# A change to a kernel

A Trainium2 kernel in raw Bass. Each change is traced through the code before it is run; then its result is given, and at the end why.

## The inputs

From the reference program:

~~~python
D_MODEL = 2048
BATCH = 1
SEQ = 512
DEPTH = 1
D_MIX = D_MODEL
NSA_HEADS = 8
NSA_KV_HEADS = 2
NSA_GROUP = NSA_HEADS // NSA_KV_HEADS
NSA_HEAD_DIM = 128
NSA_WIDTH = NSA_HEADS * NSA_HEAD_DIM
NSA_KV_WIDTH = NSA_KV_HEADS * NSA_HEAD_DIM
CMP_BLOCK = 32
CMP_STRIDE = 16
SLC_BLOCK = 64
SLC_TOP_N = 16
WINDOW = 512
SLC_QBLK = 64
WIN_QBLK = 128
RWKV_WIDTH = D_MIX - NSA_WIDTH
RWKV_HEAD_DIM = 64
RWKV_HEADS = RWKV_WIDTH // RWKV_HEAD_DIM
DECAY_LORA = 64
AAA_LORA = 64
SHIFT_COLS = 3 * RWKV_WIDTH + DECAY_LORA + AAA_LORA
NUM_BUCKETS = 32
MAX_DISTANCE = 1024
NORM_EPS = 1e-6
RWKV_GN_EPS = 64e-5
COL_Q = NSA_WIDTH
COL_KV = 6 * NSA_KV_WIDTH
COL_GATE = 3 * NSA_HEADS
COL_ZA = NSA_WIDTH
COL_ZB = RWKV_WIDTH
IN_COLS = COL_Q + COL_KV + COL_GATE + COL_ZA + SHIFT_COLS + COL_ZB
DEPTH_2 = 2
CHUNK = 64
Q_BLOCK = 128
N_MIXERS = 2
EPS = 1e-6
A_HEADS = 16
A_NOPE = 128
A_ROPE = 64
A_QK = A_NOPE + A_ROPE
A_V = 128
A_Q_LORA = 512
A_KV_LORA = 512
A_WIDTH = A_HEADS * A_V
def setup_inputs(seed=0):
    out = dict(first_inputs(seed))
    for name, value in second_inputs(seed + 1).items():
        if name != "x":
            out[name + "_2"] = value
    return out
def setup_inputs(seed=0):
    import zlib
    import numpy as np
    out = dict(_drawn_inputs(seed))
    spreads = {}
    factors = {'cmp_pos_k': 8.0,
     'rwkv_ln_b': 3.672,
     'a_norm_2': 8.0,
     'a_q_norm_2': 8.0,
     'a_kv_norm_2': 8.0,
     'a_q_gain_2': 8.0,
     'a_k_gain_2': 8.0,
     'b_norm_2': 4.89,
     'b_q_gain_2': 8.0,
     'b_k_gain_2': 8.0,
     'b_lambda_q2_2': 36.07,
     'b_lambda_k2_2': 9.693,
     'b_subln_2': 178.058,
     'b_lambda_q1_2': 2.824,
     'b_lambda_k1_2': 5.071}
    for name, (base, spread) in spreads.items():
        noise = np.random.default_rng([zlib.crc32(name.encode()), seed]).standard_normal(out[name].shape)
        drawn = base * np.exp(spread * noise) if base else spread * noise
        out[name] = __import__('jax').numpy.asarray(drawn.astype(out[name].dtype))
    for name, factor in factors.items():
        out[name] = (out[name] * factor).astype(out[name].dtype)
    return out
~~~

## The kernel

This version passes the check below. Parts that the changes do not touch are left out, as marked.

~~~python
from contextlib import ExitStack, contextmanager
import numpy as np
import concourse.bass as bass
from concourse import mybir
F32 = mybir.dt.float32
F32R = mybir.dt.float32r
I32 = mybir.dt.int32
ALU = mybir.AluOpType
ACT = mybir.ActivationFunctionType
AX = mybir.AxisListType.X
P = 128
T = 512
# ... lines 13 to 444 left out
    def matmuls(self, pe, n, bank, xh, xl, k0, start, stop, part=None, parts=2):
# ... lines 446 to 483 left out
    def tokens(self, pe, n, bank, blocks, xh, xl, k0, start=True, stop=True):
# ... lines 485 to 495 left out
def layer1_tiles(st, w):
# ... lines 497 to 502 left out
    for kc, vc in ((KS0, VS0), (KW0, VW0)):
        order += [("keys", kc + g, (kc + g) * P) for g in range(2)] + [("values", vc + g, (vc + g) * P) for g in range(2)]
# ... lines 505 to 540 left out
def nsa(k, st, tiles, ntile, res_out):
# ... lines 542 to 561 left out
    Z, EV, S = room.tiles(2), room.tiles(2), room.tiles(3)
# ... lines 563 to 607 left out
    with k.block() as block:
# ... lines 609 to 685 left out
        def _(pe):
# ... lines 687 to 755 left out
            def values(v):
                h, br = divmod(v, 3)
                O, g = B[4 + h % 2], h // HG
                pe.wait_ge(s_pt, 4 * v + 4)
                if br == 0 and h >= 2:
                    pe.wait_ge(s_out, h - 1)
                if br < 2:
                    for kb in range(TB):
                        last = mm(O[:, kb * P:T], VT[:, br, g, kb, :], PT[br][:, kb, kb * P:T], start=(br == 0 and kb == 0), stop=False)
                else:
                    last = mm(O[:, :], VC[:, g * HD:(g + 1) * HD], PTC, start=False, stop=True)
                last.then_inc(s_pv, 1)
# ... lines 768 to 781 left out
            for n in range(NALL):
# ... lines 783 to 787 left out
                if n and n % NI in ((0, 5, 9) if n < NALL - NI else (0, 4, 8)):
                    values(n // 4 - 1)
            values(3 * NH - 1)
# ... lines 791 to 855 left out
        def _(dve):
            V = nc.vector
            TTn, STT, TS = V.tensor_tensor, V.scalar_tensor_tensor, V.tensor_scalar
            def evac(t):
# ... lines 860 to 867 left out
                elif kind == "values":
# ... lines 869 to 1011 left out
    def wait(self, eng, i, *steps):
        for s in steps if i >= 0 else ():
            e, name = s.split(".")
            eng.wait_ge(self.sem[e], i * self.n[e] + self.order[e][name])
# ... lines 1016 to 1019 left out
def rwkv(k, st, tiles, first, OU):
# ... lines 1021 to 1059 left out
    N = Marks(k, "rwkvp",
              pe=["zw", "za", "ss", "rk", "tV", "tB", "tK", "tA", "bs"],
# ... lines 1062 to 1064 left out
    S = Marks(k, "rwkvs",
              pool=[f"lot{l}" for l in levels],
              pe=[f"{x}{h}{l}" for l in levels[:-1] for x in "xt" for h in halves] + ["uv"] + [f"{x}{h}{NL - 1}" for x in "xt" for h in halves] + ["pt0", "pt1", "gt", "h", "y", "q"] + [f"s{c}" for c in range(1, NCH - 1)] + ["yf"],
              act=[f"xc{h}{l}" for l in levels for h in halves] + ["uvc", "ptc0", "ptc1"],
              dve=[f"{x}{h}{l}" for l in levels[:-1] for h in halves for x in ("ta", "tb")] + [f"tb{h}{NL - 1}" for h in halves] + ["gti0", "gti1", "hb0", "hb1"] + [f"su{c}" for c in range(1, 4)] + ["qt0", "qt1"] + [f"su{c}" for c in range(4, NCH - 1)])
# ... lines 1070 to 1115 left out
    with k.block() as block:
# ... lines 1117 to 1197 left out
        def _(pe):
# ... lines 1199 to 1259 left out
            def key_roots(i):
# ... lines 1261 to 1264 left out
                N.did(last, "pe", "rk")
# ... lines 1266 to 1644 left out
        def _(dve):
# ... lines 1646 to 1682 left out
            def unit_keys(i):
                N.wait(dve, i, "pe.rk")
# ... lines 1685 to 2117 left out
def latent(k, st, units, res_out):
# ... lines 2119 to 2165 left out
    N = Marks(k, "mlap",
              pe=["k0", "k1", "kt0", "kt1", "rk0", "rk1", "qr", "qn0", "qn1", "qns"],
              act=["sk0", "sk1", "lnk", "rootk", "kh0", "kh1", "krh", "sqr", "sq0", "sq1", "lnq", "rootq"],
              pool=["kl0", "kl1", "krl", "sa0", "sa1"],
              dve=["ck0", "ck1", "meank", "dg0", "dg1", "kg0", "kr0", "kg1", "kr1", "qg", "cqh0", "cq0", "cqh1", "cq1", "meanq", "rq"])
    W = Marks(k, "mlar", dve=["sws", "qc", "qa"], act=["sw", "qrh"], pool=["qrl"])
    V_ = Marks(k, "mlav", pe=["a", "b"], act=["a", "b"])
    S = Marks(k, "mlas", pe=[f"s{u}" for u in steps], dve=[f"{x}{u}{e}" for u in steps for e in heads for x in "bm"], act=[f"x{u}{e}" for u in steps for e in heads])
# ... lines 2174 to 2206 left out
    with k.block() as block:
# ... lines 2208 to 2281 left out
        def _(pe):
            mm = nc.tensor.matmul
            ident = C("ident")
            def key(i, e):
                if i:
                    N.wait(pe, i - 1, f"dve.cq{1 - e}", f"act.sq{1 - e}")
# ... lines 2288 to 2306 left out
            def key_factors(i, e):
# ... lines 2308 to 2312 left out
                N.did(last, "pe", f"rk{e}")
# ... lines 2314 to 2316 left out
            def query(i, e):
# ... lines 2318 to 2321 left out
                N.did(st.features(pe, QNU[i], FB[1 - e][:, :], e * P, CH_, CL, 0), "pe", f"qn{e}")
# ... lines 2323 to 2327 left out
            def value(i, j):
                if i + 1 < NP:
                    N.wait(pe, i + 1, f"dve.ck{j}")
                else:
                    N.wait(pe, i, f"dve.cq{1 - j}", f"act.sq{1 - j}")
# ... lines 2333 to 2362 left out
            def values(i, j):
                R.wait(pe, i, f"act.c{2 * j + 1}1")
                V_.wait(pe, i, "act.b")
                if j:
                    O.wait(pe, i, "dve.o0")
                else:
                    O.wait(pe, i - 1, "dve.o1")
                for e in heads:
                    for b in range(TB):
                        last = mm(OB[:, half(e)], VT[:, b, blk(e)], PT[:, e, b, :], start=(b == 0), stop=(b == TB - 1))
                O.did(last, "pe", f"v{j}")
# ... lines 2374 to 2394 left out
                    last.then_inc(h_turn, 1)
                    pe.wait_ge(h_lo, c + 1)
                for h in halves:
                    st.pair(pe, (AU[0, h], AU[1, h]), TBK, k.XHT, k.XLT, 8 * h, h == 0, h == 1, ready)
            def tile(t):
                if t >= 4:
                    pe.wait_ge(a_evac, t - 3 if t < 6 else t - 1)
                for h in halves:
                    st.matmuls(pe, AU[t, h], bank_of(t), k.XHT, k.XLT, 8 * h, h == 0, h == 1)
                    if t == 2 and h == 0:
                        pe.wait_ge(h_rec, 2)
                        for b in steps:
                            last = nc.tensor.transpose(OB[:, blk(b)], RSA[:, blk(b)], ident)
                        last.then_inc(h_spread, 1)
                    if t in (6, 10) and h == 0:
                        latent_factors((6, 10).index(t))
                    if t == 14 and h == 0:
                        keys_turned(0, 0)
                    if t == 15 and h == 0:
                        key_factors(0, 0)
                        key_factors(0, 1)
            def latent_sums(x):
                pe.wait_ge(a_sum, 4 * x + 4)
                for b in steps:
                    last = mm(SB[x][:, b:b + 1], RN[:, blk(b)], C("ones", 0, 1), start=True, stop=True)
                last.then_inc(a_col, 1)
            def latent_factors(x):
                pe.wait_ge(a_rec, 2 * x + 2)
                for b in steps:
                    last = nc.tensor.transpose(SB[x][:, blk(b)], RN[:, blk(b)], ident)
                last.then_inc(a_spread, 1)
            def rotary_key():
                pe.wait_ge(kp_q, 1)
                for tb in steps:
                    last = mm(MB[:, tb:tb + 1], SQ[:, 2, blk(tb)], C("cmask", 0, 1), start=True, stop=True)
                last.then_inc(kp_m, 1)
            after = {5: [lambda: latent_sums(0)], 9: [lambda: latent_sums(1)]}
            after.update({11: [rotary_key], 13: [lambda: key(0, 0), lambda: key(0, 1)], 14: [lambda: keys_turned(0, 1)],
                          15: [lambda: rotary(0), lambda: query(0, 0)],
                          16: [lambda: query(0, 1)], 17: [lambda: query_sums(0, 0), lambda: query_sums(0, 1)],
                          AT - 1: [lambda: scores(0, 0)]})
            first_tiles()
            for t in range(2, AT):
                tile(t)
                for f in after.get(t, ()):
                    f()
            for i in range(NP):
                q = i + 1
                more = q < NP
                if more:
                    key(q, 0)
                else:
                    out_unit(0, 1)
                scores(i, 1)
                if more:
                    key(q, 1)
                    keys_turned(q, 0)
                turned(i, 0)
                if not more:
                    value(i, 0)
                scores(i, 2)
                if more:
                    keys_turned(q, 1)
                    value(i, 0)
                turned(i, 1)
                value(i, 1)
                scores(i, 3)
                if more:
                    for e in heads:
                        key_factors(q, e)
                else:
                    out_unit(1, 1)
                values(i, 0)
                if more:
                    rotary(q)
                turned(i, 2)
                if more:
                    query(q, 0)
                else:
                    out_unit(2, 1)
# ... lines 2475 to 2482 stand in the diff
            values(NP - 1, 1)
            for n in (1, 2):
                out_unit(n, 0, 0)
            for n in range(3):
                out_unit(n, 0, 1)
            for n in range(3, KT):
                out_unit(n, 1)
                out_unit(n, 0)
            S.wait(pe, NP - 1, "dve.b31")
            pe.wait_ge(o_lo, 8)
            st.matmuls(pe, OU[KT - 1, 0] + 1, SB[0], NHI, NLO, 0, True, False)
        @block.scalar
        def _(act):
            A = nc.scalar.activation
            def key_square(i, e):
                N.wait(act, i, f"pe.kt{e}")
                N.wait(act, i - 1, "pe.qns", "dve.meank")
                for tb in steps:
                    last = A(SQ[:, e, blk(tb)], MB[:, blk(tb)], ACT.Square, accum_out=KS[:, e * TB + tb:e * TB + tb + 1])
                N.did(last, "act", f"sk{e}")
            def rotary_square(i):
                N.wait(act, i, "dve.qg")
# ... lines 2505 to 2511 stand in the diff
                S.wait(act, i - 1, "pe.s3")
                N.did(A(KNH[e], KF[:, e, :], ACT.Copy), "act", f"kh{e}")
            def swapped(x, e):
                r = 64 * e
                A(SWS[r:r + 32, :], x[r + 32:r + 64, :], ACT.Copy, scale=-1.0)
                return A(SWS[r + 32:r + 64, :], x[r:r + 32, :], ACT.Copy)
            def rotary_swap(i):
                N.wait(act, i, "dve.qg")
                W.wait(act, i - 1, "dve.qa")
                swapped(QRF, 0)
                W.did(swapped(QRF, 1), "act", "sw")
            def rotary_key_swap():
                act.wait_ge(kp_s, 1)
                swapped(KPR, 0)
                swapped(KPR, 1).then_inc(kp_m, 1)
            def rotary_key_high(i):
                N.wait(act, i, "dve.kr1")
                S.wait(act, i - 1, "pe.s3")
                N.did(A(KRH, KRF, ACT.Copy), "act", "krh")
            def rotary_high(i):
                W.wait(act, i, "dve.qa")
                S.wait(act, i - 1, "pe.s3")
                W.did(A(QRH, QRF, ACT.Copy), "act", "qrh")
            def root(i, x):
                at = 0 if x == "k" else 2 * TB
                N.wait(act, i, "dve.mean" + x)
                r = RS[:, at:at + 2 * TB]
                N.did(A(r, RM[:, at:at + 2 * TB], ACT.Ln), "act", "ln" + x)
                N.wait(act, i, "act.ln" + x)
                N.did(A(r, r, ACT.Exp, scale=-0.5), "act", "root" + x)
            def value_copy(i, j):
                V_.wait(act, i, "pe." + "ab"[j])
                O.wait(act, i - 1, "pe.v1")
                V_.did(A(VT[:, 2 * j:2 * j + 2, :], FB[j][:, :].rearrange("p (b n) -> p b n", b=2), ACT.Copy), "act", "ab"[j])
            def exps(i, u):
                for e in heads:
                    j = 2 * (u % 2) + e
                    x = S_[:, u % 2, e, :]
                    S.wait(act, i, f"dve.m{u}{e}")
                    S.did(A(x, x, ACT.Exp, bias=MX[:, j:j + 1], accum_out=MX[:, 4 + j:5 + j]), "act", f"x{u}{e}")
            def copy(i, u):
                if u == 0:
                    O.wait(act, i - 1, "pe.v1")
                if u == 2:
                    O.wait(act, i, "pe.v0")
                for e in heads:
                    R.wait(act, i, f"pe.t{u}{e}")
                    R.did(A(PT[:, e, :, blk(u % 2)], TBK[e][:, :].rearrange("p (b t) -> p b t", t=P), ACT.Copy), "act", f"c{u}{e}")
            def high(i):
                O.wait(act, i, "dve.o1")
                if spilled(i):
                    if spilled(i - 1):
                        act.wait_ge(o_spill, 32 * (i - 4))
                    x = r32(HI)
                else:
                    if i >= 4:
                        V_.wait(act, NP - 1, "pe.b")
                    x = k.XH[:, slot(i):slot(i) + 2, :] if i < 4 else k.RESR[:, slot(i):slot(i) + 2, :]
                O.did(A(x, Z[i % 2], ACT.Copy), "act", "hi")
            def square(c):
                act.wait_ge(a_evac, c + 1)
                if c >= 3:
                    act.wait_ge(a_sum, c - 2)
                A(SQ[:, c % 3, :], RAW[:, c, :], ACT.Square).then_inc(a_sq, 1)
            def mean_root(x):
                act.wait_ge(a_mean, x + 1)
                A(RS[:, 0:TB], RS[:, 0:TB], ACT.Sqrt).then_inc(a_root, 1)
            def sigmoid(t):
                g = t - KPE_TILE - 1
                act.wait_ge(a_evac, t + 1)
                if g >= 2:
                    act.wait_ge(a_gate, g - 1)
                A(SG[g % 2], GT[:, g % 2, :], ACT.Sigmoid).then_inc(a_sig, 1)
            def split_ahead(x):
                for c in range(4 * x, 4 * x + 4):
                    act.wait_ge(a_norm, c + 1)
                    A(CH_[c], RAW[:, c, :], ACT.Copy).then_inc(a_hi, 1)
            def rotary_key_square():
                act.wait_ge(a_evac, KPE_TILE + 1)
                act.wait_ge(a_sum, 8)
# ... lines 2592 to 2651 left out
                value_copy(i, 1)
                st.split_high(act, UT + 4 * i + 5)
                if not more:
                    high(i - 1)
                if more:
                    key_high(q, 0)
                    key_high(q, 1)
                    rotary_key_high(q)
                exps(i, 3)
                if more:
                    rotary_square(q)
                copy(i, 2)
                if more:
                    rotary_swap(q)
                    query_square(q, 0)
                st.split_high(act, UT + 4 * i + 6)
                copy(i, 3)
                if more:
                    rotary_high(q)
                    query_square(q, 1)
                if more:
                    root(q, "q")
            high(NP - 1)
            last = UT + 4 * NP + 3
            for n in range(KT):
                for u in range(last, OU[n, 0] + 4):
                    st.split_high(act, u)
                last = max(last, OU[n, 0] + 4)
                act.wait_ge(o_evac, n + 1)
                if n >= 2:
                    act.wait_ge(o_acc, n - 1)
                A(SQO[:, n % 2, :], RT[n % 6], ACT.Square).then_inc(o_sq, 1)
                A(NHI[n], RT[n % 6], ACT.Copy, scale=k.prm("b_norm", n)).then_inc(o_hi, 1)
        @block.gpsimd
        def _(pool):
            Pt = nc.gpsimd.tensor_tensor
            def rotary_added(i, e):
                N.wait(pool, i, "act.sqr", f"act.sq{e}")
                x = SQ[rows(e), e, :]
                N.did(Pt(x, x, SQ[rows(e), 2, :], ALU.add), "pool", f"sa{e}")
            for x in halves:
                pool.wait_ge(a_sq, 4 * x + 2)
                if x:
                    pool.wait_ge(a_spread, x)
                Pt(RN, SQ[:, 4 * x % 3, :], SQ[:, (4 * x + 1) % 3, :], ALU.add).then_inc(a_sum, 2)
                for c in (4 * x + 2, 4 * x + 3):
                    pool.wait_ge(a_sum, c)
                    pool.wait_ge(a_sq, c + 1)
                    Pt(RN, RN, SQ[:, c % 3, :], ALU.add).then_inc(a_sum, 1)
            for i in range(NP):
                N.wait(pool, i - 1, "pool.sa1")
                for e in heads:
                    N.wait(pool, i, f"act.kh{e}")
                    S.wait(pool, i - 1, "pe.s3")
                    N.did(Pt(KNL[e], KF[:, e, :], f32(KNH[e]), ALU.subtract), "pool", f"kl{e}")
                N.wait(pool, i, "act.krh")
                N.did(Pt(KRL, KRF, f32(KRH), ALU.subtract), "pool", "krl")
                N.wait(pool, i, "pool.krl")
                rotary_added(i, 0)
                W.wait(pool, i, "act.qrh")
                N.wait(pool, i, "pool.sa0")
                W.did(Pt(QRL, QRF, f32(QRH), ALU.subtract), "pool", "qrl")
                W.wait(pool, i, "pool.qrl")
                rotary_added(i, 1)
            N.wait(pool, NP - 1, "pool.sa1")
            for n in range(KT):
                pool.wait_ge(o_sq, n + 1)
                if n == 0:
                    nc.gpsimd.tensor_copy(ACC, SQO[:, 0, :]).then_inc(o_acc, 1)
                else:
                    pool.wait_ge(o_acc, n)
                    nc.gpsimd.tensor_tensor(ACC, ACC, SQO[:, n % 2, :], ALU.add).then_inc(o_acc, 1)
        @block.vector
        def _(dve):
            V = nc.vector
            TTn, STT, TS = V.tensor_tensor, V.scalar_tensor_tensor, V.tensor_scalar
            def do(name, ins):
                N.did(ins, "dve", name)
            def key_copy(i, e):
                N.wait(dve, i, f"pe.k{e}")
# ... lines 2732 to 2738 stand in the diff
                do(f"cq{e}", TTn(QNL[e], FB[1 - e][:, :], f32(QNH[e]), ALU.subtract))
            def key_means(i):
                N.wait(dve, i, "act.sk1")
                kpc = KPC.unsqueeze(1).broadcast_to([P, 2, TB])
                do("meank", STT(out=RM[:, 0:2 * TB].rearrange("p (e b) -> p e b", e=2), in0=KS.rearrange("p (e b) -> p e b", e=2), scalar=1.0 / QK, in1=kpc, op0=ALU.mult, op1=ALU.add))
            def key_diagonals(i):
                N.wait(dve, i, "act.rootk")
                for e in heads:
                    r = RS[:, e * TB:(e + 1) * TB].unsqueeze(2).broadcast_to([P, TB, P])
                    do(f"dg{e}", V.tensor_copy(SQ[:, e, :].rearrange("p (b t) -> p b t", t=P), r))
            def keys(i):
                N.wait(dve, i - 1, "pool.krl")
                for e in heads:
                    N.wait(dve, i, f"pe.rk{e}")
                    x = KF[:, e, :]
                    do(f"kg{e}", STT(out=x, in0=x, scalar=GK, in1=FB[e][:, :], op0=ALU.mult, op1=ALU.mult))
                    do(f"kr{e}", TTn(KRF[rows(e), :], KPR[rows(e), :], FB[e][rows(e), :], ALU.mult))
            def rotary_gain(i):
                N.wait(dve, i, "pe.qr")
                W.wait(dve, i - 1, "pool.qrl")
                do("qg", TS(QRF, FB[0][:, :], k.prm("q_gain", 1), None, ALU.mult))
            def rotary_turn(i):
                x = QRF
                W.wait(dve, i, "act.sw")
                W.did(TTn(SWS, SWS, SIN, ALU.mult), "dve", "sws")
                W.did(TTn(x, x, COS, ALU.mult), "dve", "qc")
                W.wait(dve, i, "dve.qc")
                W.did(TTn(x, x, SWS, ALU.add), "dve", "qa")
            def query_factors(i):
                N.wait(dve, i, "pe.qns")
                do("meanq", TS(RM[:, 2 * TB:4 * TB], MB[:, 2 * TB:4 * TB], 1.0 / QK, EPS, ALU.mult, ALU.add))
                N.wait(dve, i, "act.rootq")
                do("rq", TS(RQ[i % 2], RS[:, 2 * TB:4 * TB], QK ** -0.5, None, ALU.mult))
            def bias(i, u):
                S.wait(dve, i, f"pe.s{u}")
                N.wait(dve, i, "dve.rq")
                for e in heads:
                    j = 2 * (u % 2) + e
                    x = S_[:, u % 2, e, :]
                    if u < 2:
                        R.wait(dve, i - 1, f"pe.t{u + 2}{e}")
                    else:
                        R.wait(dve, i, f"pe.t{u - 2}{e}")
                    c = e * TB + u
                    S.did(STT(out=x, in0=SB[e][:, :], scalar=RQ[i % 2][:, c:c + 1], in1=DM[:, u, :], op0=ALU.mult, op1=ALU.add), "dve", f"b{u}{e}")
                    S.wait(dve, i, f"dve.b{u}{e}")
                    S.did(V.tensor_reduce(MX[:, j:j + 1], x, AX, ALU.max, negate=True), "dve", f"m{u}{e}")
            def scale(i, u):
                for e in heads:
                    j = 2 * (u % 2) + e
                    x = S_[:, u % 2, e, :]
                    S.wait(dve, i, f"act.x{u}{e}")
                    R.did(V.reciprocal(MX[:, 8 + j:9 + j], MX[:, 4 + j:5 + j]), "dve", f"r{u}{e}")
                    R.wait(dve, i, f"dve.r{u}{e}")
                    R.did(TS(x, x, MX[:, 8 + j:9 + j], None, ALU.mult), "dve", f"p{u}{e}")
            def output(i, j):
                O.wait(dve, i, f"pe.v{j}")
                if j == 0:
                    dve.wait_ge(z_in[i % 2], 16 * (i // 2) + 16)
                z = Z[i % 2][:, :, half(j)]
                O.did(TTn(z, OB[:, :].rearrange("p (e q) -> p e q", e=2), z, ALU.mult), "dve", f"o{j}")
            def low(i):
                O.wait(dve, i, "act.hi")
                x = slice(slot(i), slot(i) + 2)
                if spilled(i):
                    O.did(TTn(r32(Z[i % 2]), Z[i % 2], HI, ALU.subtract), "dve", "lo")
                elif i < 4:
                    O.did(TTn(k.XL[:, x, :], Z[i % 2], f32(k.XH[:, x, :]), ALU.subtract), "dve", "lo")
                else:
                    O.did(TTn(k.RESR[:, 8 + slot(i):10 + slot(i), :], Z[i % 2], f32(k.RESR[:, x, :]), ALU.subtract), "dve", "lo")
            def out_evac(n):
                st.used(dve, OU[n, 0])
                dve.wait_ge(rt_in[n % 6], 16 * (n // 6) + 16)
                TTn(RT[n % 6], OBK[n % 3][:, :], RT[n % 6], ALU.add).then_inc(o_evac, 1)
            def out_low(n):
                dve.wait_ge(o_hi, n + 1)
                STT(out=NLO[n], in0=RT[n % 6], scalar=k.prm("b_norm", n), in1=f32(NHI[n]), op0=ALU.mult, op1=ALU.subtract).then_inc(o_lo, 1)
            def evac(t):
                g = t - KPE_TILE - 1
                st.used(dve, AU[t, 1])
# ... lines 2819 to 2984 left out
def layer3(k, st, units, carry):
    nc, d = k.nc, k.d
    B, C = k.PSB, k.c
    HALF = range(2)
# ... lines 2989 to 3034 left out
    p_scores, p_turned, p_values, p_osq, p_qt, p_ksum, p_rk, p_v, p_lam, p_ot = (s("d_pe_" + x) for x in (
        "scores", "turned", "values", "out_sums", "q_turned", "k_sums", "key_factors", "v_tokens", "lambda", "out_turned"))
# ... lines 3037 to 3063 left out
    with k.block() as block:
# ... lines 3065 to 3108 left out
        def _(pe):
# ... lines 3110 to 3133 left out
            def values(b, halves=HALF):
                pe.wait_ge(v_ptl, TB * b + TB)
                pe.wait_ge(v_evac, evacs(b, 5))
                if b + 1 < BH:
                    pe.wait_ge(v_key, 2 * b + 4)
                else:
                    pe.wait_ge(v_bias, NS * BH)
                for j in halves:
                    out = ob(b)[j][:, :]
                    for x in range(TB):
                        vh, vl = (v[b % 2][x // 2][:, x % 2, blk(j)] for v in (VTH, VTL))
                        mm(out, vh, PTH[:, x, :], start=(x == 0), stop=False)
                        mm(out, vh, PTL[:, x, :], start=False, stop=False)
                        last = mm(out, vl, PTH[:, x, :], start=False, stop=(x == TB - 1))
                    last.then_inc(p_values, 1)
# ... lines 3149 to 3221 left out
            for p in range(BH):
# ... lines 3223 to 3229 left out
                if b >= 0:
                    values(b)
# ... lines 3232 to 3261 left out
            values(b, (0,))
            scores(a, 1)
            values(b, (1,))
# ... lines 3265 to 3275 left out
            values(a)
# ... lines 3277 to 3763 left out
~~~

## The check

Each version is built for the chip and then run in the instruction-level simulator with its race detector on. The run must end, and the outputs must be finite and agree with the reference within bounds. A version can fail by a data race, a semaphore race, a deadlock, NaN or inf, wrong values, a read of memory that it has not written, or a refusal by the build. The simulator fills memory that was never written with NaN and refuses most reads of bytes that still belong to an earlier tile.

## Change 1, to the kernel above

~~~diff
--- before.py
+++ after.py
@@ -2475,8 +2475,8 @@
                 turned(i, 3)
                 if more:
                     query(q, 1)
+                    values(i, 1)
                     query_sums(q, 0)
-                    values(i, 1)
                     query_sums(q, 1)
                     scores(q, 0)
             out_unit(0, 0, 0)
@@ -2505,7 +2505,7 @@
                 N.wait(act, i - 1, "pool.sa0", "pool.sa1")
                 N.did(A(SQ[:, 2, :], FB[0][:, :], ACT.Square), "act", "sqr")
             def query_square(i, e):
-                N.wait(act, i, f"dve.cq{e}", f"pe.rk{e}")
+                N.wait(act, i, f"pe.qn{e}", f"pe.rk{e}")
                 N.did(A(SQ[:, e, :], FB[1 - e][:, :], ACT.Square), "act", f"sq{e}")
             def key_high(i, e):
                 N.wait(act, i, f"dve.kg{e}")
@@ -2732,7 +2732,7 @@
                 N.wait(dve, i - 1, f"pool.kl{e}")
                 do(f"ck{e}", V.tensor_copy(KF[:, e, :], FB[e][:, :]))
             def query_copy(i, e):
-                N.wait(dve, i, f"pe.qn{e}")
+                N.wait(dve, i, f"act.sq{e}")
                 S.wait(dve, i - 1, "pe.s3")
                 do(f"cqh{e}", V.tensor_copy(QNH[e], FB[1 - e][:, :]))
                 N.wait(dve, i, f"dve.cqh{e}")
~~~

### Trace

1. The hunks.
- PE loop: `values(i, 1)` moves from between `query_sums(q, 0)` and `query_sums(q, 1)` to before both. It touches OB, VT, PT and SQ, with MB for the sums.
- ACT `query_square`: the wait on `dve.cq{e}` becomes `pe.qn{e}`. It reads bank FB[1-e] and writes SQ[:, e].
- DVE `query_copy`: the wait on `pe.qn{e}` becomes `act.sq{e}`. It reads FB[1-e] and writes QNH[e] and QNL[e].

2. Does the move of `values(i, 1)` break a count? `values` marks O `v1` and `query` marks N `qn1`. The only N mark for the sums is `qns`, after `qn1` in the list, and the order `qn1`, `qns` is unchanged. The O marks keep v0, then v1. Counts hold.

3. Can `values(i, 1)` stall where it now stands? It waits for `act.c31`, V_ `b` and `dve.o0`. ACT issues `copy(i, 3)` before `query_square(q, 1)`, so c31 needs sq0 at most, not sq1. sq0 needs `pe.qn0` and `pe.rk0`, both issued earlier on PE. `o0` needs `pe.v0`, also earlier. The position of `output(i, 0)` on DVE is left out. If it follows `query_copy(q, 1)`, it needs sq1, which needs qn1, already issued. The old order also had `values(i, 1)` ahead of `qns`, so o0 could not follow `query_factors(q)`. Nothing printed shows a consumer of `query_sums(q, 0)` alone.

4. Data around the move: `values` writes OB and reads PT and VT, each behind its own R, V_ or O wait. The sums use MB and SQ. The body of `query_sums` is left out, but it gets later, and SQ is rewritten only by `key_square`, which waits for `pe.qns` of the previous pair. No overlap follows.

5. FB[1-e]: old order was qn, cqh, cq, sq; new order is qn, sq, cqh, cq. The Trainium skill's PSUM page says a ScalarE read and a VectorE read of one bank × quadrant collide. ACT now waits for `pe.qn{e}`, so it reads after PE's write. DVE waits for `act.sq{e}`, marked by the ACT instruction itself, so its reads follow both the square and, through it, qn. The two reads remain serial. For e=0 the bank is FB[1], for e=1 it is FB[0]. The square of one e and the copy of the other may overlap, in different banks.

6. Who refills FB? The last reader is now DVE instead of ACT. `key` waits on both `dve.cq{1-e}` and `act.sq{1-e}`, and in the last pair `value` waits on both as well. Before that, `value(i, j)` waits for `dve.ck{j}` of pair i+1, which follows that key. So no printed refill used `act.sq` as proxy for `cq`.

7. SQ[:, e]: sq no longer carries what cq implied. Among its earlier users are `key_diagonals` (DVE write) and `key_factors` (PE read), closed by `pe.rk{e}`, kept in the wait. Pool's `rotary_added` still waits for `act.sq{e}`. QNH and QNL are still guarded by `pe.s3` of the previous pair.

8. Could `scores(q, 0)` have relied on sq implying cq? It reads QNH and QNL; its wait lines are left out. `key` and `value` name both marks separately, but that does not settle `scores`.

9. Is there a wait cycle between ACT and DVE? Before sq0, ACT holds `exps(i, 3)` (needs m3), `copy(i, 2)` (needs turned 2) and `rotary_swap(q)` (needs qg). qg precedes cqh0 in the N list. qn0 follows `turned(i, 2)` on PE. For m3, `bias(i, 3)` must precede `query_copy(q, 0)` on DVE; DVE's schedule is left out.

10. Before sq1, ACT holds `split_high`, `copy(i, 3)` and `rotary_high(q)`. `turned(i, 3)` precedes `query(q, 1)` on PE, so c3's input is ready if qn1 is. `rotary_high` needs `dve.qa`. A `rotary_turn(q)` placed after `query_copy(q, 1)` would deadlock, but that order is left out. `rotary_turn` needs only `act.sw`, which precedes sq0, so an order that works exists. For q=0 ACT's prologue is left out as well.

11. Mark counts: sq0 and sq1 keep their ACT positions, and cqh0 to cq1 their DVE positions. Each wait is a threshold on one engine's own semaphore, so no other increment meets it.

12. No fault follows from the printed lines. The residual risk is a deadlock in the unseen DVE order (steps 9 and 10), then a race in `scores`. The riskiest new access is DVE's read of FB[1-e] after ACT's, closed by `N.wait(dve, i, f"act.sq{e}")`. The forecast is a pass.

Verdict before the run: it passes the check (chance of passing: 73 in 100).

### Result

The version passed the check. It also gave the right result on a Trainium2 chip.

## Why change 1 passed

A near version failed with a data race:

~~~text
PsumBankConflict: PSUM bank conflict (core 0): Activation READ(PS6) and the earlier DVE READ(PS6) both use PSUM bank 6, partitions 0-31, and nothing orders them: the earlier instruction is DVE instruction #1711 and engine Activation is only synchronized with DVE instructions through #1710.
Prior Instruction I-22508 : DVE TensorCopy wait:S[mlap_pe]>=8 out=[dt.float32r@EXTR_56_set+2048:[[3584, 128], [1, 512]]] in=[dt.float32@PS6_set:[[512, 128], [1, 512]]]  update:S[mlap_dve]++1
[cut]
~~~

From that version to this one:

~~~diff
--- before.py
+++ after.py
@@ -2733,5 +2733,5 @@
                 do(f"ck{e}", V.tensor_copy(KF[:, e, :], FB[e][:, :]))
             def query_copy(i, e):
-                N.wait(dve, i, f"pe.qn{e}")
+                N.wait(dve, i, f"act.sq{e}")
                 S.wait(dve, i - 1, "pe.s3")
                 do(f"cqh{e}", V.tensor_copy(QNH[e], FB[1 - e][:, :]))
~~~

The riskiest point is that two engines read the same query bank. `query_square` (ACT) and `query_copy` (DVE) both read `FB[1 - e]`. The old code put ACT after DVE with `dve.cq{e}`. The change makes ACT wait only for `pe.qn{e}` and `pe.rk{e}`, so DVE needs an order against ACT. That is `N.wait(dve, i, f"act.sq{e}")`: the mark is on the square itself, which in turn waited for `pe.qn{e}`, so `cqh{e}` and `cq{e}` come after both the matmul and the square.

The near version differs only in that line. Its DVE copy kept `pe.qn{e}`, so both readers started from the same mark. The message shows it: a DVE TensorCopy waiting on `S[mlap_pe]>=8` (`qn0` is eighth in the `pe` list, first pair) and an Activation read, both on PSUM bank 6 with nothing ordering them; the Activation instruction is likely `query_square(0, 0)`. The deciding rule is from the PSUM page: two engines on one bank and quadrant at once collide, two reads included; the message applies it.

Refilling is safe because `key` names both `dve.cq{1 - e}` and `act.sq{1 - e}`, as does the last-pair branch of `value`. The diagonals in `SQ[:, e]` stay covered by `pe.rk{e}`.

The trace in hindsight. The forecast was right, and step 5 decided it; steps 6 and 7 added the refill and `SQ` cover. Step 4 is false in "SQ is rewritten only by `key_square`": `key_diagonals`, `query_square`, `rotary_square` and Pool's `rotary_added` write it too. For the sums' slots in the next pair, the first printed rewrite is `key_square`, which does wait for `pe.qns`, so the conclusion stands. Steps 3, 4, 8, 9 and 10 leaned on left-out bodies or schedules. The simulator run settles the deadlock doubts of steps 9 and 10 and the race doubt of step 8 for this version; the chip run separately gave the right result.

To carry over. When a change reverses the order in which ACT and DVE read one PSUM bank, check that the new later reader waits on a mark the earlier reader itself makes, or on one that implies it, and that every refill waits for both readers, directly or through such a mark.
